# A change to a kernel

A Trainium2 kernel in raw Bass. Each change is traced through the code before it is run; then its result is given, and at the end why.

## The inputs

From the reference program:

~~~python
D_MODEL = 1024
BATCH = 1
SEQ = 256
DEPTH = 2
HEAD_DIM = 64
N_HEADS = D_MODEL // HEAD_DIM
SB_HEADS = N_HEADS // 4
DIL_HEADS = N_HEADS - SB_HEADS
DIL_PATTERNS = ((128, 1), (512, 4), (2048, 16))
DIL_GROUP_HEADS = DIL_HEADS // len(DIL_PATTERNS)
OUT_WIDTH = (SB_HEADS + DIL_GROUP_HEADS) * HEAD_DIM
BLOCK = 128
N_BUCKETS = 32
MAX_DISTANCE = 2048
D_FF = 2816
RWKV_HEAD = 64
RWKV_HEADS = D_MODEL // RWKV_HEAD
D_DECAY_LORA = 64
D_AAA_LORA = 64
D_GATE_LORA = 160
NORM_EPS = 1e-6
GN_EPS = 64e-5
NEG_INF = -1e30
N_EVEN = (DEPTH + 1) // 2
N_ODD = DEPTH // 2
GRID_W = 64
CTX_LEN = 256
Q_BLOCK = 128
ROPE_THETA = 10000.0
EPS = 1e-6
N_MOD = 6
N_BRANCH = 3
CONV_DIM = 512
CONV_WIDTH = 31
MLA_HEADS = 8
MLA_Q_RANK = 384
MLA_KV_RANK = 256
MLA_NOPE = 64
MLA_ROPE = 32
MLA_V = 64
MLA_QK = MLA_NOPE + MLA_ROPE
GQA_HEADS = 8
GQA_KV_HEADS = 2
GQA_HEAD_DIM = 64
GQA_GROUP = GQA_HEADS // GQA_KV_HEADS
FFN_CONV_WIDTH = 3
MLA_SCALE = MLA_QK ** -0.5
def setup_inputs(seed=0):
    out = dict(first_inputs(seed))
    for name, value in second_inputs(seed + 1).items():
        if name != "x":
            out[name + "_2"] = value
    return out
def setup_inputs(seed=0):
    import zlib
    import numpy as np
    out = dict(_drawn_inputs(seed))
    spreads = {}
    factors = {'attn_q_norm': 7.578,
     'attn_k_norm': 7.41,
     'rw_w1': 8.0,
     'rw_w2': 8.0,
     'rw_a1': 3.104,
     'rw_a2': 3.08,
     'rw_kk': 5.546,
     'rw_lnx_g': 2.925,
     'rw_lnx_b': 8.0,
     'ctx_2': 4.494,
     'b_mod_2': 5.698,
     'g_norm1_2': 8.0,
     'g_norm2_2': 3.517,
     'b_gate_2': 8.0,
     'conv_dw_b_2': 8.0,
     'conv_ln_g_2': 8.0,
     'conv_ln_b_2': 8.0,
     'g_q_a_2': 8.0,
     'w_q_b_2': 3.815,
     'g_kv_a_2': 8.0,
     'g_mla_q_2': 8.0,
     'g_mla_k_2': 8.0,
     'g_gqa_q_2': 8.0,
     'g_gqa_k_2': 8.0,
     'ffn_dw_b_2': 8.0}
    for name, (base, spread) in spreads.items():
        noise = np.random.default_rng([zlib.crc32(name.encode()), seed]).standard_normal(out[name].shape)
        drawn = base * np.exp(spread * noise) if base else spread * noise
        out[name] = __import__('jax').numpy.asarray(drawn.astype(out[name].dtype))
    for name, factor in factors.items():
        out[name] = (out[name] * factor).astype(out[name].dtype)
    return out
~~~

## The kernel

This version passes the check below. Parts that the changes do not touch are left out, as marked.

~~~python
from contextlib import ExitStack
import concourse.bass as bass
import concourse.mybir as mybir
import numpy as np
F32 = mybir.dt.float32
F32R = mybir.dt.float32r
BF16 = mybir.dt.bfloat16
ALU = mybir.AluOpType
ACT = mybir.ActivationFunctionType
AX_X = mybir.AxisListType.X
P = 128
D = 1024
KT = D // P
S = 256
# ... lines 15 to 36 left out
QUARTERS = 4
RING = 3
BLOCKS = 16
# ... lines 40 to 142 left out
class Weights:
# ... lines 144 to 146 left out
    def take(self, blocks=1):
        t, b = divmod(self.n, BLOCKS)
        if b == 0:
            self.pe.wait_ge(self.loaded[t % RING], 16 * (t // RING + 1))
            self.pending = t > 0
        self.n += blocks
        return self.ring[:, t % RING, b * P:(b + blocks) * P]
    def used(self, mm):
        if self.pending:
            mm.then_inc(self.freed, 1)
            self.pending = False
    def skip(self):
        self.n += -self.n % BLOCKS
def build(nc, d, out, ffn_tiles, stream_tiles):
    tiles = d["weights"].shape[0]
    ctx = ExitStack()
    with ctx:
# ... lines 164 to 187 left out
        def parts(name, at, *shape):
            return nc.alloc_sbuf_tensor_at(name, [P, *shape], F32R, offset=arena_at + 4 * at)
# ... lines 190 to 199 left out
        ps = ctx.enter_context(nc.psum_tensor("ps", [P, 8, 512], F32))
# ... lines 201 to 228 left out
        merged_parts = [parts("merged_high", 14336, 4, S), parts("merged_low", 10240, 4, S)]
# ... lines 230 to 262 left out
        LORA_TILE = ffn_tiles[2] + FTILES
# ... lines 264 to 267 left out
        T_first = [carve(16384 + 1024 * c, RW_HEADS, HD, parts=HD) for c in range(NT)]
# ... lines 269 to 283 left out
        root_parts = nc.alloc_sbuf_tensor_at("root_parts", [P, S], F32R, offset=rstd_at + 4 * 768)[0:ROOTS, :]
        qk_root = [std[0:ROOTS, i, 0:S] for i in range(2)]
        qk_inverse = [rstd[0:ROOTS, i, 0:S] for i in range(2)]
# ... lines 287 to 292 stand in the diff
        mod_part = carve(8192, 2 * MOD_GROUP, 2)
        gp = [carve(4096 + 1032 * i, 4, S + 2) for i in range(2)]
        tc = [carve(6160 + 1024 * i, 4, S) for i in range(2)]
# ... lines 296 to 325 left out
        STREAMS = [dict(i=0, x=cx, cond=1, layer=0, slot=0, rope=False, full=True, ready="c_ready", need=0),
                   dict(i=1, x=x[:], cond=0, layer=0, slot=S, rope=True, full=True, ready="x_ready", need=6),
                   dict(i=2, x=cx, cond=1, layer=1, slot=0, rope=False, full=False, ready="c_ready", need=2),
                   dict(i=3, x=x[:], cond=0, layer=1, slot=S, rope=True, full=True, ready="x_ready", need=8)]
        NORMS = {0: 6, 1: 8, 2: 10, 3: 11}
        FULL = {0: 0, 1: 1, 3: 2}
        HEADS = MH + GH
# ... lines 333 to 339 stand in the diff
            halves_first += len(t["halves"])
            t["ends"] = dict(enumerate((2, 4, 6, 8, 10, 11, 12, 14, 16, 18, 20) if t["full"] else (2, 3, 4, 5)))
            if t["full"]:
                t["ends"].update({19 + p: 22 + 2 * p for p in range(12)})
            t["mm"] = mm_first
            mm_first += MM_STREAM if t["full"] else MM_KEYS
        loaded = [sem(f"tile_loaded{i}") for i in range(RING)]
        mod_in = [sem(f"mod_loaded{i}") for i in range(2)]
# ... lines 348 to 354 stand in the diff
            gn_sum gn_mean gn_sq bonus_gated y_ready
            c_ready cond_in cond_ready mod_used mod_done w_high w_low h_high h_low half_high half_low half_used stream_h_high stream_h_low up_used conv_done silu_ready in_sq in_ss in_std in_normed glu_gated glu_in glu_sum glu_sq glu_ss glu_std glu_norm part_high part_low branch_sum
            mq_sq mq_ss q_summed mk_sq mk_ss mk_std mk_normed rot_m_done rot_used roped at_s at_max at_e at_p at_t at_pt at_o""".split()
# ... lines 358 to 361 left out
        def _(sp):
# ... lines 363 to 381 left out
            def behind_ffn(n):
                refill(ffn_tiles[n], min(FTILES, tiles - RING - ffn_tiles[n]), s["w_low"], 2 * n * FTILES + 2, 2)
            def behind_others(first, last):
                refill(first, last - first, s["freed"], first + 1, 1)
            def behind_halves(t):
                split = t["halves"]
# ... lines 388 to 398 left out
                upto = again
                while both(upto):
                    upto += 1
                refill(t["tile"] + again, upto - again, s["half_low"], t["half"] + split.index(2 * again) + 2, 2)
                return t["tile"] + upto
            for n in range(len(ffn_tiles)):
# ... lines 405 to 411 stand in the diff
            whole = out.rearrange("p (k t) -> p k t", k=KT)
            for q in range(QUARTERS):
                sp.wait_ge(s["x_ready"], 9 * QUARTERS + q + 1)
# ... lines 415 to 417 left out
        def _(pool):
            nc.gpsimd.memset(zero_row[:], 0.0).then_inc(s["zero_set"], 1)
            def ffn(n):
                if n == 0:
                    pool.wait_ge(s["const_loaded"], 16)
                if n == MOD_FFNS - 1:
                    pool.wait_ge(s["y_ready"], 1)
# ... lines 425 to 461 left out
            for p in range(QUARTERS):
                ms = slice(2 * p, 2 * p + 2)
                pool.wait_ge(s["mm_evac"], mm0 + 24 + p)
                nc.gpsimd.tensor_tensor(rw_bonus[:, ms, :], rw_bonus[:, ms, :], rw_g[:, ms, :], ALU.mult).then_inc(s["bonus_gated"], 1)
# ... lines 466 to 477 left out
        def _(pe):
# ... lines 479 to 507 left out
            def project_out(kt, rhs):
                for p in range(4):
# ... lines 510 to 513 left out
                    mm.then_inc(s["proj_ready"], 1)
            def ffn(n, h_need, ahead=None):
# ... lines 516 to 545 left out
                def first_gate():
                    for m in range(2):
                        pe.wait_ge(s["w_high"], 2 * u0 + m + 1)
                        into = ps[:, 0, m * S:(m + 1) * S]
# ... lines 550 to 565 left out
                def plain_gate():
                    into = [ps[:, 0, m * S:(m + 1) * S] for m in range(2)]
# ... lines 568 to 594 left out
                def down(t, i, buf, j, last=False):
# ... lines 596 to 600 left out
                    for r, m in order:
# ... lines 602 to 607 left out
                        opens = plain and isinstance(j, int) and j == r == m % 2 == 0
# ... lines 609 to 660 left out
            halves = [0]
            def split_block():
                opens = w.n % (BLOCKS // 2) == 0
                if opens:
                    pe.wait_ge(s["half_low"], halves[0] + 1)
                    w.pending = w.pending or w.n % BLOCKS == 0
                    halves[0] += 1
                b = w.n % (BLOCKS // 2) * P
                w.n += 1
                high, low = [half_parts[:, (halves[0] - 1) % 3, part, b:b + P] for part in range(2)]
                return high, low, opens
            def three(into, pairs_of_parts, opens, start, stop):
                for n, (stationary, moving) in enumerate(pairs_of_parts):
                    mm = pe.matmul(into, stationary, moving, start=start and n == 0, stop=stop and n == 2, skip_group_check=True)
                    if n == 0:
                        w.used(mm)
                    if n == 1 and opens:
                        mm.then_inc(s["half_used"], 1)
                return mm
# ... lines 680 to 682 left out
            def split_row():
                high, _, opens = split_block()
# ... lines 685 to 689 left out
            def split_one(blocks, among=None):
                free_bank()
                for m in blocks:
                    for k in range(KT):
                        high, low, opens = split_block()
# ... lines 695 to 703 left out
            def split_opening(i, filler=True):
                for m in range(2):
                    into = ps[:, mm_n[0] % 4, m * S:(m + 1) * S]
                    if m == 0:
                        free_bank()
                    blocks = [split_block() for _ in range(KT)]
# ... lines 710 to 716 left out
                    for k, (high, low, opens) in enumerate(blocks):
                        mm = pe.matmul(into, low, stream_high[:, k, :], start=False, stop=False, skip_group_check=True)
                        if opens:
                            mm.then_inc(s["half_used"], 1)
# ... lines 721 to 726 left out
            def attention():
# ... lines 728 to 739 left out
                mm.then_inc(s["sb_z"], 1)
# ... lines 741 to 743 left out
                def sums(i):
                    for m in range(6):
                        if m % 2 == 0:
                            pe.wait_ge(s["qk_sq"], 3 * i + m // 2 + 1)
# ... lines 748 to 756 left out
                pe.wait_ge(s["sb_neg"], 1)
# ... lines 758 to 761 left out
                pe.wait_ge(s["qk_normed"], 3)
                pe.wait_ge(s["sb_sp"], 1)
# ... lines 764 to 768 left out
                mm.then_inc(s["sb_cum"], 1)
                def value(g, steps):
                    for k in steps:
                        high, low, opens = split_row()
# ... lines 773 to 775 left out
                    if k == KT - 1:
                        mm.then_inc(s["v_ready"], 1)
# ... lines 778 to 783 left out
                pe.wait_ge(s["sb_arg"], 1)
# ... lines 785 to 793 left out
                def scores(js):
# ... lines 795 to 797 left out
                    for g in range(3):
                        for part in range(2):
                            for j in js:
                                at, r, hh = 1 + 3 * ((j + 1) % 2) + g, rows_of(j), GROUP * g + j
                                q, k = qk[r, 4 + hh // 2, :], qk[r, 10 + hh // 2, :]
                                if part == 0:
                                    pe.matmul(ps[:, at, 0:P], q[:, 0:P], k[:, 0:P], start=True, stop=True)
                                    continue
# ... lines 806 to 808 left out
                def turn(j):
                    pe.wait_ge(s["dl_p"], j + 1)
                    for g in range(3):
                        for c in range(3):
                            cols = slice(c * P, (c + 1) * P)
                            mm = pe.transpose(ps[:, 1 + 3 * ((j + 1) % 2) + g, cols], logit[:, j % 2, g, cols], C("ident"))
                    mm.then_inc(s["dl_t"], 1)
                def weigh(js):
                    for j in js:
                        pe.wait_ge(s["dl_pt"], j + 1)
                    for g in range(3):
                        for tt in range(NT):
                            for j in js:
                                o, c = ps[rows_of(j), 7, (j // 2) * S:(j // 2 + 1) * S], S + (GROUP * g + j) * HD
                                mm = pe.matmul(o[:, tt * P:S], val[:, tt, c:c + HD], probT[:, j % 2, g, tt * S:(S, SBW)[tt]], start=(g == tt == 0),
                                               stop=(g == 2 and tt == 1), skip_group_check=True)
                                if g == 2 and tt == 1:
                                    mm.then_inc(s["dl_o"], 1)
                pe.wait_ge(s["v_evac"], 1)
                pe.wait_ge(s["qk_normed"], 6)
# ... lines 829 to 841 left out
                pe.wait_ge(s["v_evac"], 2)
                weigh((0, 1))
                warm(0, 3)
                pe.wait_ge(s["sb_w"], 1)
                for two in ((0, 1), (2, 3)):
                    for tt in range(NT):
                        for i in two:
                            o = ps[rows_of(i), 0, (i // 2) * S:(i // 2 + 1) * S]
                            mm = pe.matmul(o[:, tt * P:S], val[:, tt, i * HD:(i + 1) * HD], z_abs[:, i, tt * S:(S, SBW)[tt]], start=(tt == 0), stop=(tt == 1),
                                           skip_group_check=True)
                mm.then_inc(s["sb_o"], 1)
                turn(2)
                turn(3)
# ... lines 855 to 861 stand in the diff
                        blocks = [split_block() for _ in range(4)]
                        if p or m:
                            for k, (high, low, opens) in enumerate(blocks):
                                xh, xl = [v[:, k, :] for v in merged_parts]
                                mm = three(into, ((high, xh), (high, xl), (low, xh)), opens, k == 0, k == 3)
# ... lines 867 to 873 stand in the diff
                            mm = pe.matmul(into, low, merged_parts[0][:, k, :], start=False, stop=False, skip_group_check=True)
                            if opens:
# ... lines 876 to 882 stand in the diff
                mm0 = mm_n[0]
                rows = [slice(0, HD), slice(HD, P)]
                heads = [[(2 * b + p % 2, p // 2) for p in range(4)] for b in range(NB)]
                in_turn = (0, 2, 1, 3)
                column = lambda m, half=0: slice(m * P + half * HD, m * P + P if half is None else m * P + (half + 1) * HD)
# ... lines 888 to 893 left out
                def narrow():
# ... lines 895 to 898 left out
                    for k in range(KT):
                        mm = pe.matmul(ps[:, 5, 0:S], w.take(), x[:, k, :], start=(k == 0), stop=(k == KT - 1))
                        w.used(mm)
                    mm.then_inc(s["mm_ready"], 2)
                    mm_n[0] += 2
                def widen_loras():
                    pe.wait_ge(s["mm_evac"], mm0 + 2)
                    for p in range(4):
                        if p == 3:
                            pe.wait_ge(s["mm_evac"], mm0 + 3)
                        for m in range(2):
                            block = w.take()
                            for half, bank in ((0, mm_n[0] % 4), (1, 4 + p)):
                                mm = pe.matmul(ps[:, bank, m * S:(m + 1) * S], block[rows[half]], lora[rows[half], 0, :], start=True, stop=True)
                            w.used(mm)
# ... lines 914 to 916 left out
                def widen_pair(src, rows, among=None):
                    pe.wait_ge(s["mm_evac"], mm_n[0] - 3)
                    for m in range(2):
                        for k, n in enumerate(rows):
                            mm = pe.matmul(ps[:, mm_n[0] % 4, m * S:(m + 1) * S], w.take()[0:n, :], src[0:n, k, :],
                                           start=(k == 0), stop=(k == len(rows) - 1))
                            w.used(mm)
                            if among is not None:
# ... lines 925 to 927 left out
                def project(i, p, halfway=None):
                    for m in range(2):
                        for k in range(KT):
                            if p == 0:
                                mixed_quarter(i, m, k)
                            mm = pe.matmul(ps[:, mm_n[0] % 4, m * S:(m + 1) * S], w.take(), mixed[i][:, k, :], start=(k == 0), stop=(k == KT - 1))
# ... lines 934 to 1071 left out
                def outputs(c, g):
                    pe.wait_ge(s["rw_us"], 2 * c + g + 1)
                    for n, two in enumerate(both_halves(g)):
                        for b, p, m, half in two:
                            pe.matmul(ps[rows[half], g, at(m)], Us[:, column(m, half)], Arb[c][b][:, p], start=(n == 0), stop=False, skip_group_check=True)
                        for b, p, m, half in two:
                            mm = pe.matmul(ps[rows[half], g, at(m)], rw_v[:, c, column(m, half)], Ark[c][b][:, p], start=False, stop=(c == 0),
                                           skip_group_check=True)
# ... lines 1080 to 1083 left out
                def state_update():
                    pe.wait_ge(s["rw_us"], 2)
                    for g in range(2):
                        for two in both_halves(g):
                            for b, p, m, half in two:
                                pe.matmul(ps[rows[half], 2, m * HD:(m + 1) * HD], b_tok[:, column(m, half)], Us[:, column(m, half)], start=True, stop=False,
                                          skip_group_check=True)
# ... lines 1091 to 1156 left out
                    widen_pair(g_lora, (P, P))
                pe.wait_ge(s["mm_evac"], mm_n[0] - 3)
                warm(mm_n[0] % 4, 1)
# ... lines 1160 to 1181 stand in the diff
                for m, rows in widths:
                    for k in range(kt):
                        mm = pe.matmul(ps[rows, mm_n[0] % 4, m * S:(m + 1) * S], w.take()[:, 0:rows.stop - rows.start], rhs(k),
                                       start=(k == 0), stop=(k == kt - 1))
                        w.used(mm)
# ... lines 1187 to 1195 left out
            def stream(t):
# ... lines 1197 to 1199 left out
                if i == 3:
                    latent_key_sums(STREAMS[2])
# ... lines 1202 to 1209 left out
                wv = [split_block() for _ in range(KT)]
                for tt in range(NT):
                    for k, (high, low, opens) in enumerate(wv):
                        xh, xl = [v[:, k, tt * P:(tt + 1) * P] for v in (stream_high, stream_low)]
                        mm = three(ps[:, mm_n[0] % 4, tt * S:tt * S + P], ((xh, high), (xl, high), (xh, low)), opens and tt == 0, k == 0, k == KT - 1)
# ... lines 1215 to 1336 left out
                def gate_blocks(first, last):
                    for at in range(first, last):
                        m, k = divmod(at, KT)
                        high, low, opens = split_block()
# ... lines 1341 to 1373 left out
                def branch(number, moving, behind=None):
                    pe.wait_ge(s["part_low"], 7 * n + number)
                    for p in range(4):
                        pe.wait_ge(s["mm_evac"], mm_n[0] - 3)
                        for m in range(2):
                            for k in range(4):
                                high, low, opens = split_block()
# ... lines 1381 to 1390 left out
                def out_product(p, m, k, block, opens):
                    high, low = block[0:2]
                    xh, xl = [v[:, k, :] for v in branch_parts]
                    into = ps[:, (mm_n[0] + p) % 4, m * S:(m + 1) * S]
# ... lines 1395 to 1403 left out
                for q in (2, 3):
# ... lines 1405 to 1407 left out
                    if q == 3:
                        mm.then_inc(s["half_used"], 1)
                    for k in (2 * q, 2 * q + 1):
                        mm = out_product(0, 1, k, lower[k], False)
                mm.then_inc(s["proj_ready"], 1)
                for p in range(1, 4):
# ... lines 1414 to 1418 left out
                    mm.then_inc(s["proj_ready"], 1)
# ... lines 1420 to 1433 left out
        def _(actv):
# ... lines 1435 to 1437 left out
            def squares(src, need, into):
                count = need[1]
                for p in range(QUARTERS):
# ... lines 1441 to 1444 left out
                    a(into[:, 2 * p:2 * p + 2, :], src[:, 2 * p:2 * p + 2, :], ACT.Square).then_inc(s["sq_ready"], 1)
# ... lines 1446 to 1532 left out
            halves = [0]
            def high_halves(t, upto):
                while halves[0] < t["half"] + upto:
                    u = halves[0]
# ... lines 1537 to 1543 stand in the diff
            def attention():
                t = FIRST
                for q in range(QUARTERS):
                    actv.wait_ge(s["h_ready"], QUARTERS + q + 1)
                    a(stream_high[:, 2 * q:2 * q + 2, :], h[:, 2 * q:2 * q + 2, :], ACT.Copy).then_inc(s["stream_h_high"], 1)
                def pair(p):
                    high_halves(t, 2 * p + 4)
                    if p >= 2:
                        actv.wait_ge(s["mm_ready"], p + 1)
                        a(sq_pair[:, p - 2, :], ps[:, p % 4, :], ACT.Square).then_inc(s["qk_sq"], 1)
# ... lines 1554 to 1577 left out
                actv.wait_ge(s["sb_z"], 1)
                a(z_abs, ps[:, 4:8, 0:SBW], ACT.Abs, scale=SCALE).then_inc(s["sb_abs"], 1)
                high_halves(t, 9)
                actv.wait_ge(s["sb_abs"], 1)
                link(a(z_abs, z_abs, ACT.Exp, scale=-1.0))
                pair(3)
                a(z_log, z_abs, ACT.Ln, bias=1.0).then_inc(s["sb_log"], 1)
# ... lines 1585 to 1589 left out
                high_halves(t, 19)
# ... lines 1591 to 1593 left out
                high_halves(t, 21)
                actv.wait_ge(s["v_ready"], 1)
                a(val[:, :, 0:512], ps[:, 0:2, :], ACT.Copy).then_inc(s["v_evac"], 1)
                actv.wait_ge(s["sb_arg"], 1)
                a(z_abs, z_log, ACT.Exp).then_inc(s["sb_w"], 1)
                take_bias(2)
                take_bias(3)
                high_halves(t, 23)
# ... lines 1602 to 1604 left out
                high_halves(t, 25)
                exponentials(1)
                turned(0)
                high_halves(t, 26)
                actv.wait_ge(s["v_ready"], 2)
                a(val[:, 0, 512:1024], ps[:, 0, :], ACT.Copy)
                a(val[:, 1, 512:1024], ps[:, 7, :], ACT.Copy).then_inc(s["v_evac"], 1)
                turned(1)
                exponentials(2)
# ... lines 1614 to 1623 stand in the diff
                def evac(dst, func, bias=0.0, last=True, rows=P, m=None, incs=1):
                    actv.wait_ge(s["mm_ready"], mm_n[0] + 1)
                    src = ps[0:rows, mm_n[0] % 4, :]
                    src = src.rearrange("p (m t) -> p m t", m=2) if m is None else src[:, m * S:(m + 1) * S]
# ... lines 1628 to 1767 left out
                a(y[:, 4:8, P:S], ps[:, 1, :].rearrange("p (m t) -> p m t", m=4), ACT.Copy).then_inc(s["rw_ys2"], 1)
                for p in range(4):
# ... lines 1770 to 1780 stand in the diff
                def step(j, buf, i, t, first=False):
                    def side_out(side, need, done):
# ... lines 1783 to 1794 left out
                ahead = STREAMS[t["i"] + 1] if t["i"] < 2 else None
# ... lines 1796 to 1816 left out
            def ahead(t):
                bank = mm_n[0] - t["mm"]
                if bank in t["ends"]:
                    high_halves(t, min(t["ends"][bank] + 2, 20 if bank <= 10 and t["full"] else len(t["halves"])))
            def stream(t):
                i, full, slot, l = t["i"], t["full"], t["slot"], t["layer"]
                def evac(dst, func=ACT.Copy, bias=0.0, last=True, rows=slice(0, P), cols=slice(0, 512), fold=2, square=None, squared=None, gain=None):
# ... lines 1824 to 1828 left out
                    if square is not None:
# ... lines 1830 to 1993 left out
        def _(dve):
            link = Link(dve, s["dve_step"])
            tt, ts, stt = nc.vector.tensor_tensor, nc.vector.tensor_scalar, nc.vector.scalar_tensor_tensor
# ... lines 1997 to 2003 left out
            def splitter(n):
# ... lines 2005 to 2020 left out
                def normed_low():
                    for q in range(QUARTERS):
                        ks = slice(2 * q, 2 * q + 2)
                        dve.wait_ge(s["normed_high"], QUARTERS * n + q + 1)
                        minus(normed_parts[:, 1, ks, :], h[:, ks, :], normed_parts[:, 0, ks, :]).then_inc(s["normed_low"], 1)
# ... lines 2026 to 2062 left out
            def ffn(n, h_need, then=None, ahead=None):
# ... lines 2064 to 2154 left out
                for b in range(4):
# ... lines 2156 to 2162 left out
                    stt(out=xb, in0=ps[:, 4 + b, :], scalar=0.5, in1=xb, op0=ALU.mult, op1=ALU.add).then_inc(s["x_ready"], 1)
            def add_projection(n):
                for p in range(4):
                    dve.wait_ge(s["proj_ready"], 4 * n + p + 1)
# ... lines 2167 to 2172 left out
            halves = [0]
            def lows(t, upto):
                while halves[0] < t["half"] + upto:
                    u = halves[0]
                    tile, half = divmod(t["halves"][u - t["half"]], 2)
                    dve.wait_ge(s["half_high"], u + 1)
                    stt(out=half_parts[:, u % 3, 1, :], in0=ring[:, (t["tile"] + tile) % RING, half * HALF:(half + 1) * HALF], scalar=1.0,
                        in1=half_parts[:, u % 3, 0, :], op0=ALU.mult, op1=ALU.subtract).then_inc(s["half_low"], 1)
                    halves[0] += 1
            def inverse_parts(root, inverse):
                low = slice(32, ROOTS)
                link(nc.vector.reciprocal(inverse, root))
                link(nc.vector.tensor_copy(root_parts, inverse))
                stt(out=root_parts[low], in0=inverse[low], scalar=1.0, in1=root_parts[low], op0=ALU.mult, op1=ALU.subtract)\
# ... lines 2187 to 2190 left out
            def attention():
                t = FIRST
# ... lines 2193 to 2195 left out
                for q in range(QUARTERS):
                    ks = slice(2 * q, 2 * q + 2)
                    dve.wait_ge(s["stream_h_high"], q + 1)
                    stt(out=stream_low[:, ks, :], in0=h[:, ks, :], scalar=1.0, in1=stream_high[:, ks, :], op0=ALU.mult, op1=ALU.subtract)\
# ... lines 2200 to 2204 left out
                def normed(i):
                    for p in range(3):
# ... lines 2207 to 2209 left out
                        stt(out=v, in0=v, scalar=V("k_norm" if i else "q_norm"), in1=ps[:, 5 + p, :], op0=ALU.mult, op1=ALU.mult).then_inc(s["qk_normed"], 1)
                def logits(j):
# ... lines 2212 to 2215 left out
                    link(stt(out=L, in0=ps[:, b:b + 3, 0:SBW], scalar=SCALE, in1=bias[:, 3 * j:3 * j + 3, :],
# ... lines 2217 to 2221 left out
                def shares(j):
                    L = logit[:, j % 2]
                    dve.wait_ge(s["dl_e"], j + 1)
                    link(nc.vector.reciprocal(den[:, j % 2], den[:, j % 2]))
                    ts(L[:, :, 0:P], L[:, :, 0:P], den[:, j % 2, 0:1], None, ALU.mult)
# ... lines 2227 to 2235 stand in the diff
                dve.wait_ge(s["sb_abs"], 1)
                zp = ps[:, 4:8, 0:SBW]
                ts(z_sp, zp, SCALE, 0.0, ALU.mult, ALU.max)
                lows(t, 9)
                for i in range(SB_HEADS):
                    ins = stt(out=z_neg[:, i, :], in0=ps[:, 4 + i, 0:SBW], scalar=SCALE, in1=neg, op0=ALU.mult, op1=ALU.add)
                    if i == SB_HEADS - 1:
                        ins.then_inc(s["sb_neg"], 1)
                lows(t, 11)
                dve.wait_ge(s["sb_log"], 1)
                dve.wait_ge(s["sb_neg"], 1)
# ... lines 2247 to 2250 left out
                ins.then_inc(s["sb_sp"], 1)
# ... lines 2252 to 2256 left out
                dve.wait_ge(s["sb_cum"], 1)
                tt(z_log, z_neg, ps[:, 4:8, 0:SBW], ALU.subtract).then_inc(s["sb_arg"], 1)
# ... lines 2259 to 2276 left out
                merged_low(0, 0)
                merged_low(1, 7)
                nc.vector.memset(den, 0.0).then_inc(s["merged_ready"], 1)
# ... lines 2280 to 2282 left out
            def rwkv(mm0):
# ... lines 2284 to 2287 left out
                parts = lambda v, n: v.rearrange("p (n t) -> p n t", n=n)
# ... lines 2289 to 2336 left out
                tt(cum, cum, mid.unsqueeze(2).broadcast_to((P, 2 * KT, P + 1)), ALU.subtract).then_inc(s["rw_pow"], 1)
# ... lines 2338 to 2362 left out
                for p in range(4):
# ... lines 2364 to 2367 left out
                    stt(out=AR_a[:, n, :], in0=AR_a[:, n, :], scalar=-1.0, in1=grow[:, n, 0:P], op0=ALU.mult, op1=ALU.mult).then_inc(s["rw_ab"], 1)
# ... lines 2369 to 2397 left out
                def masks(n):
# ... lines 2399 to 2401 left out
                    tt(Arb[c][b], by[:, :, P:S], wide("upto"), ALU.mult).then_inc(s["rwA_masked"], 1)
                    dve.wait_ge(s["rwA"], 2 * n + 2)
                    tt(Aak[b], ky[:, :, 0:P], wide("above"), ALU.mult)
                    tt(Ark[c][b], ky[:, :, P:S], wide("upto"), ALU.mult).then_inc(s["rwA_masked"], 1)
                rows_of = [slice(SMALL * r, SMALL * (r + 1)) for r in range(P // SMALL)]
# ... lines 2407 to 2415 left out
                def solution(c):
                    for g in range(2):
                        dve.wait_ge(s["top_C"], 4 * c + 2 + g + 1)
                        nc.vector.tensor_copy(Tt[c][0:HD, 8 * g:8 * g + 8, HD:P], parts(ps[0:HD, 6 + g, :], 8)).then_inc(s["top_T"], 1)
# ... lines 2420 to 2422 left out
                def outputs(c, g):
                    dve.wait_ge(s["rw_y"], 2 * c + g + 1)
                    nc.vector.tensor_copy(y[:, 4 * g:4 * g + 4, c * P:(c + 1) * P], parts(ps[:, g, :], 4)).then_inc(s["rw_ys"], 1)
# ... lines 2426 to 2436 left out
                for half, r in enumerate(rows):
                    ins = tt(S0[r, :, half * HD:(half + 1) * HD], parts(ps[r, 2, :], KT), s_scale[r, :].unsqueeze(2).broadcast_to((HD, KT, HD)), ALU.mult)
# ... lines 2439 to 2450 left out
                for p in range(4):
                    dve.wait_ge(s["gn_sum"], p + 1)
                    stt(out=pair(y, p), in0=ps[:, 4 + p, :], scalar=-1.0 / HD, in1=pair(y, p), op0=ALU.mult, op1=ALU.add).then_inc(s["gn_mean"], 1)
                def gated(p):
# ... lines 2455 to 2461 stand in the diff
                for p in range(4):
                    dve.wait_ge(s["table_spread"], 6 + 5 + p)
                    link.wait()
                    for m in (2 * p, 2 * p + 1):
                        link.mark(stt(out=y[:, m, :], in0=y[:, m, :], scalar=V("lnx_g", m), in1=ps[:, 4 + p, (m % 2) * S:(m % 2 + 1) * S],
                                      op0=ALU.mult, op1=ALU.mult))
                    dve.wait_ge(s["bonus_gated"], p + 1)
                    link.wait()
# ... lines 2470 to 2475 stand in the diff
                sc = 24 + KT
                link(stt(out=gain_mod.unsqueeze(2), in0=mod[l][:, sc:sc + KT, cond:cond + 1], scalar=1.0,
                         in1=vec[:, VCOL["g_norm2"] + KT * l:VCOL["g_norm2"] + KT * l + KT].unsqueeze(2), op0=ALU.add, op1=ALU.mult))
# ... lines 2479 to 2483 left out
                for k in range(KT):
                    ins = stt(out=h[:, k, :], in0=src[:, k, :], scalar=gain_mod[:, k:k + 1], in1=rstd[:, 0, 0:S], op0=ALU.mult, op1=ALU.mult)
                    if k % 2 == 1:
                        ins.then_inc(s["h_scaled"], 1)
            def conv_ffn(n, t):
# ... lines 2489 to 2494 left out
                def step(j, buf, i, t, first=False):
                    def taps(side):
                        for tap, q in [(tap, 2 * side + m) for tap in range(3) for m in range(2)]:
                            f = (22 if q < 2 else 0) + 2 * j + q % 2
                            src = gp[buf][:, q, tap:tap + S]
                            if tap == 0:
                                link.mark(ts(tc[buf][:, q, :], src, col(f + w_at), col(f + b_at), ALU.mult, ALU.add))
                                continue
                            dve.wait_ge(link.sem, link.loop + link.n - 1 + (q % 2 if tap == 2 else 0))
                            ins = stt(out=tc[buf][:, q, :], in0=src, scalar=col(f + w_at + 44 * tap), in1=tc[buf][:, q, :],
# ... lines 2505 to 2511 left out
                    opens = first and t == 1
                    low(2 if opens else t, i)
                    dve.wait_ge(s["up_used"], at + j + 1)
                    taps(1)
                    if not opens:
# ... lines 2517 to 2584 left out
            def open_ahead(t):
# ... lines 2586 to 2588 left out
                for q in range(QUARTERS):
                    ks = slice(2 * q, 2 * q + 2)
                    tt(h[:, ks, :], scaled_x[:, ks, :], rstd[:, 1:2, 0:S].broadcast_to((P, 2, S)), ALU.mult).then_inc(s["h_scaled"], 1)
                shifted_low(t["layer"], t["cond"], 0, stream_high, stream_low, "stream_h_high", t["i"] + 1, "stream_h_low")
                lows(t, 2)
            def stream(t, mm):
# ... lines 2595 to 2616 left out
                def depthwise_conv(blocks, taps=range(TAPS)):
                    for tap in taps:
                        for b in blocks:
# ... lines 2620 to 2623 left out
                            dve.wait_ge(link.sem, link.n - len(blocks) + 1 + (blocks.index(b) if tap == TAPS - 1 else 0))
# ... lines 2625 to 2705 left out
                def row_max(j):
# ... lines 2707 to 2709 left out
                    stt(out=m, in0=m, scalar=-1.0, in1=q_scale[:, 2 * j:2 * j + 2], op0=ALU.mult, op1=ALU.mult).then_inc(s["at_max"], 1)
# ... lines 2711 to 2773 left out
                nc.vector.memset(rden, 0.0).then_inc(s["merged_ready"], 1)
                for p in range(4):
# ... lines 2776 to 2778 left out
                    dve.wait_ge(s["proj_ready"], 4 * (2 + n) + p + 1)
# ... lines 2780 to 2833 left out
def pack_weights(a):
    out, ffn_tiles, stream_tiles = [], [], []
    def at_ffn():
        ffn_tiles.append(sum(len(b) for b in out) // BLOCKS)
# ... lines 2838 to 2857 left out
    for l, full in ((0, True), (0, True), (1, False), (1, True)):
# ... lines 2859 to 2887 left out
def kernel(**inputs):
# ... lines 2889 to 2893 left out
    weights, ffn_tiles, stream_tiles = pack_weights(a)
# ... lines 2895 to 2905 left out
~~~

## The check

Each version is built for the chip and then run in the instruction-level simulator with its race detector on. The run must end, and the outputs must be finite and agree with the reference within bounds. A version can fail by a data race, a semaphore race, a deadlock, NaN or inf, wrong values, a read of memory that it has not written, or a refusal by the build. The simulator fills memory that was never written with NaN and refuses most reads of bytes that still belong to an earlier tile.

## Change 1, to the kernel above

~~~diff
--- before.py
+++ after.py
@@ -287,6 +287,7 @@
         gn_square = carve(16416, KT, S)
         spread = [parts("spread_table", 2048, D)[0:ROOTS, :], parts("spread_ones", 20480, D)[0:ROOTS, :]]
         y = h
+        y_parts = [parts("y_high_home", 4096, KT, S), parts("y_low_home", 6144, KT, S)]
         mod_w = [carve(4096, MOD_GROUP, D), carve(11752, MOD_GROUP, D)]
         cond_row = [carve(7168, D), carve(17896, D)]
         mod_prod = carve(14824, MOD_GROUP, D)
@@ -333,7 +334,8 @@
         MM_STREAM, MM_KEYS = 43, 8
         mm_first = 8 + 27
         FIRST = dict(halves=[*range(28)], half=0, tile=ffn_tiles[0] + FTILES)
-        halves_first = len(FIRST["halves"])
+        CLOSE = dict(halves=[*range(8)], half=len(FIRST["halves"]), tile=ffn_tiles[3] - 4, full=False)
+        halves_first = len(FIRST["halves"]) + len(CLOSE["halves"])
         for t in STREAMS:
             t["halves"] = [*range(20), *range(25, 69)] if t["full"] else [*range(5)]
             t["half"], t["tile"] = halves_first, stream_tiles[t["i"]]
@@ -348,7 +350,7 @@
         NAMES = """freed const_loaded x_loaded gate_scaled normed_high normed_low squares_added zero_set act_step dve_step pool_step
             sq_ready ss_ready std_ready h_ready x_ready gate_ready up_ready gate_used act_ready last_act down_done bank_done h_scaled
             mm_ready mm_evac proj_ready side_in bias_mm bias_row bias_out bias_ready flip_ready flip_used
-            v_ready v_evac qk_sq qk_normed merged_high merged_low sb_z sb_abs sb_log sb_sp sb_neg sb_cum sb_arg sb_w sb_o merged_ready
+            v_ready v_evac qk_sq qk_normed mixed_high mixed_low sb_z sb_abs sb_log sb_sp sb_neg sb_cum sb_arg sb_w sb_o merged_ready
             dl_s dl_max dl_e dl_p dl_t dl_pt dl_o out_done
             kept_h mix_ready rw_pow rw_decay rw_factor rw_factors rw_sq table_ss table_sqrt table_inverse table_spread rw_r_out rw_rk rw_side bonus_sum bonus_done
             bonus_biased rw_turned rw_v_turned rwA rwA_copied rwA_masked rw_ab diag_kept small_done small_zero small_spread top_B top_Bs top_C top_T rw_x rw_xs rw_u rw_us rw_y rw_s rw_ys rw_ys2 rw_s0
@@ -405,7 +407,7 @@
                 behind_ffn(n)
                 after = ffn_tiles[n] + FTILES
                 upto = ffn_tiles[n + 1] if n + 1 < len(ffn_tiles) else tiles - RING
-                for t in [FIRST] * (n == 0) + [t for t in STREAMS if after <= t["tile"] < upto]:
+                for t in [FIRST] * (n == 0) + [CLOSE] * (n == 2) + [t for t in STREAMS if after <= t["tile"] < upto]:
                     behind_others(after, t["tile"])
                     after = behind_halves(t)
                 behind_others(after, upto)
@@ -855,7 +857,7 @@
                 pe.wait_ge(s["dl_pt"], 3)
                 warm(4, 3)
                 weigh((2, 3))
-                pe.wait_ge(s["merged_low"], 1)
+                pe.wait_ge(s["mixed_low"], 1)
                 for p in range(4):
                     for m in range(2):
                         into = ps[:, p, m * S:(m + 1) * S]
@@ -867,7 +869,7 @@
                             continue
                         for k, (high, low, opens) in enumerate(blocks):
                             if k % 2 == 0:
-                                pe.wait_ge(s["merged_high"], k // 2 + 1)
+                                pe.wait_ge(s["mixed_high"], k // 2 + 1)
                             mm = pe.matmul(into, high, merged_parts[0][:, k, :], start=(k == 0), stop=False, skip_group_check=True)
                             w.used(mm)
                         for k, (high, low, opens) in enumerate(blocks):
@@ -876,7 +878,7 @@
                                 mm.then_inc(s["half_used"], 1)
                         for k, (high, low, opens) in enumerate(blocks):
                             if k % 2 == 0:
-                                pe.wait_ge(s["merged_low"], k // 2 + 1)
+                                pe.wait_ge(s["mixed_low"], k // 2 + 1)
                             mm = pe.matmul(into, high, merged_parts[1][:, k, :], start=False, stop=(k == 3), skip_group_check=True)
                     mm.then_inc(s["proj_ready"], 1)
             def rwkv():
@@ -1160,22 +1162,32 @@
                 spread_pairs((0, 1, 2))
                 pe.wait_ge(s["mm_evac"], mm_n[0])
                 warm(mm_n[0] % 4, 3)
-                for q in range(3):
-                    pe.wait_ge(s["y_ready"], q + 1)
+                for q in range(QUARTERS):
+                    pe.wait_ge(s["mixed_high"], 2 + q + 1)
                     if q == 1:
                         spread_pairs((3,))
-                    for m in range(KT):
-                        for k in (2 * q, 2 * q + 1):
-                            mm = pe.matmul(ps[:, m // 2, (m % 2) * S:(m % 2 + 1) * S], w.take(), y[:, k, :], start=(k == 0 and m % 2 == 0), stop=False,
-                                           skip_group_check=True)
-                            w.used(mm)
-                pe.wait_ge(s["y_ready"], 4)
-                for m in range(KT):
-                    for k in (6, 7):
-                        mm = pe.matmul(ps[:, m // 2, (m % 2) * S:(m % 2 + 1) * S], w.take(), y[:, k, :], start=False, stop=(k == 7), skip_group_check=True)
-                        w.used(mm)
-                    if m % 2 == 1:
-                        mm.then_inc(s["proj_ready"], 1)
+                    for half in range(2):
+                        ms = range(4 * half, 4 * half + 4)
+                        blocks = [(m, k, *split_block()) for m in ms for k in (2 * q, 2 * q + 1)]
+                        into = lambda m: ps[:, m // 2, (m % 2) * S:(m % 2 + 1) * S]
+                        if q == half == 0:
+                            for m, k, high, low, opens in blocks:
+                                mm = pe.matmul(into(m), high, y_parts[0][:, k, :], start=(k == 0 and m % 2 == 0), stop=False, skip_group_check=True)
+                                w.used(mm)
+                            for m, k, high, low, opens in blocks:
+                                mm = pe.matmul(into(m), low, y_parts[0][:, k, :], start=False, stop=False, skip_group_check=True)
+                                if opens:
+                                    mm.then_inc(s["half_used"], 1)
+                            pe.wait_ge(s["mixed_low"], 2 + 1)
+                            for m, k, high, low, opens in blocks:
+                                pe.matmul(into(m), high, y_parts[1][:, k, :], start=False, stop=False, skip_group_check=True)
+                            continue
+                        pe.wait_ge(s["mixed_low"], 2 + q + 1)
+                        for m, k, high, low, opens in blocks:
+                            yh, yl = [v[:, k, :] for v in y_parts]
+                            mm = three(into(m), ((high, yh), (high, yl), (low, yh)), opens, k == 0 and m % 2 == 0, k == KT - 1)
+                            if k == KT - 1 and m % 2 == 1:
+                                mm.then_inc(s["proj_ready"], 1)
                 w.skip()
             def one(widths, kt, rhs):
                 pe.wait_ge(s["mm_evac"], mm_n[0] - 3)
@@ -1537,7 +1549,7 @@
                     tile, half = divmod(t["halves"][u - t["half"]], 2)
                     tile += t["tile"]
                     actv.wait_ge(loaded[tile % RING], 16 * (tile // RING + 1))
-                    if u >= 3:
+                    if u >= 3 and (t is not CLOSE or u - t["half"] >= 3):
                         actv.wait_ge(s["half_used"], u - 1)
                     a(half_parts[:, u % 3, 0, :], ring[:, tile % RING, half * HALF:(half + 1) * HALF], ACT.Copy).then_inc(s["half_high"], 1)
                     halves[0] += 1
@@ -1614,10 +1626,10 @@
                 exponentials(3)
                 turned(2)
                 actv.wait_ge(s["sb_o"], 1)
-                a(merged_parts[0][:, 0:2, :], ps[:, 0, :].rearrange("p (m t) -> p m t", m=2), ACT.Copy).then_inc(s["merged_high"], 1)
+                a(merged_parts[0][:, 0:2, :], ps[:, 0, :].rearrange("p (m t) -> p m t", m=2), ACT.Copy).then_inc(s["mixed_high"], 1)
                 turned(3)
                 actv.wait_ge(s["dl_o"], GROUP)
-                a(merged_parts[0][:, 2:4, :], ps[:, 7, :].rearrange("p (m t) -> p m t", m=2), ACT.Copy).then_inc(s["merged_high"], 1)
+                a(merged_parts[0][:, 2:4, :], ps[:, 7, :].rearrange("p (m t) -> p m t", m=2), ACT.Copy).then_inc(s["mixed_high"], 1)
                 high_halves(t, 28)
             def rwkv(h_need):
                 mm0 = mm_n[0]
@@ -1770,11 +1782,22 @@
                     actv.wait_ge(s["gn_mean"], p + 1)
                     a(gn_square[:, 2 * p:2 * p + 2, :], y[:, 2 * p:2 * p + 2, :], ACT.Square).then_inc(s["gn_sq"], 1)
                 evac(rw_g[:, 0:2, :], ACT.Copy)
+                high_halves(CLOSE, 3)
                 actv.wait_ge(s["table_ss"], 4)
                 a(head_root, ps[0:ROOTS, 4, 0:S], ACT.Sqrt, bias=GN_EPS, scale=1.0 / HD).then_inc(s["table_sqrt"], 1)
                 evac(rw_g[:, 2:4, :], ACT.Copy)
                 evac(rw_g[:, 4:6, :], ACT.Copy)
                 evac(rw_g[:, 6:8, :], ACT.Copy)
+                def high_outputs(q):
+                    actv.wait_ge(s["y_ready"], q + 1)
+                    a(y_parts[0][:, 2 * q:2 * q + 2, :], y[:, 2 * q:2 * q + 2, :], ACT.Copy).then_inc(s["mixed_high"], 1)
+                high_outputs(0)
+                high_outputs(1)
+                high_halves(CLOSE, 4)
+                high_outputs(2)
+                high_halves(CLOSE, 6)
+                high_outputs(3)
+                high_halves(CLOSE, 8)
             def conv_ffn(n, t):
                 base, at = n * FPAIRS, (n - 4) * FPAIRS
                 high, _ = splitter(n)
@@ -2227,9 +2250,9 @@
                     ts(L[:, :, P:SBW], L[:, :, P:SBW], den[:, j % 2, 1:2], None, ALU.mult).then_inc(s["dl_p"], 1)
                 def merged_low(i, bank):
                     ms = slice(2 * i, 2 * i + 2)
-                    dve.wait_ge(s["merged_high"], i + 1)
+                    dve.wait_ge(s["mixed_high"], i + 1)
                     stt(out=merged_parts[1][:, ms, :], in0=ps[:, bank, :].rearrange("p (m t) -> p m t", m=2), scalar=1.0, in1=merged_parts[0][:, ms, :],
-                        op0=ALU.mult, op1=ALU.subtract).then_inc(s["merged_low"], 1)
+                        op0=ALU.mult, op1=ALU.subtract).then_inc(s["mixed_low"], 1)
                 lows(t, 6)
                 distance_bias()
                 lows(t, 8)
@@ -2455,7 +2478,13 @@
                     dve.wait_ge(s["gn_sq"], p + 1)
                     dve.wait_ge(s["mm_evac"], mm0 + 24 + p)
                     link.mark(tt(pair(y, p), pair(y, p), pair(rw_g, p), ALU.mult))
+                def low_outputs(q):
+                    ks = slice(2 * q, 2 * q + 2)
+                    dve.wait_ge(s["mixed_high"], 2 + q + 1)
+                    stt(out=y_parts[1][:, ks, :], in0=y[:, ks, :], scalar=1.0, in1=y_parts[0][:, ks, :], op0=ALU.mult, op1=ALU.subtract)\
+                        .then_inc(s["mixed_low"], 1)
                 gated(0)
+                lows(CLOSE, 3)
                 dve.wait_ge(s["table_sqrt"], 4)
                 inverse_parts(head_root, head_inverse)
                 gated(1)
@@ -2470,6 +2499,10 @@
                     tt(pair(y, p), pair(y, p), pair(rw_bonus, p), ALU.add).then_inc(s["y_ready"], 1)
                     if p < 2:
                         gated(p + 2)
+                    low_outputs(p)
+                    if p in (1, 2):
+                        lows(CLOSE, 3 + p)
+                lows(CLOSE, 8)
                 first_low(3)
                 add_projection(1)
             def mod_norm(n, src, l, cond):
~~~

### Trace

1. Hunks in order.
- `y_parts`: two F32R views at arena words 4096 and 6144, `KT*S` = 2048 words each, so 4096..8192.
- `CLOSE`: 8 halves, `half` 28, `tile` `ffn_tiles[3] - 4`. Stream halves now start at 36.
- `merged_high/low` semaphores renamed `mixed_high/low`; their users in PE, ACT and DVE attention are renamed.
- SP: `[CLOSE] * (n == 2)` joins the refill plan.
- PE `rwkv`: the output projection into banks 0..3 uses `split_block` halves and `y_parts`, with incs of `half_used` and `proj_ready`.
- ACT: the `half_used` wait is skipped for the first three CLOSE halves; `high_outputs` and `high_halves(CLOSE, ...)` are added.
- DVE: `low_outputs` and `lows(CLOSE, ...)` are added.

2. Weight order. The old loop took q, then m in 0..7, then k in (2q, 2q+1). The new one takes q, half, m in 4*half..4*half+3, then the same two k. Block 0 is (m0,k0), block 8 is (m4,k0), block 63 is (m7,k7). The sequence is identical, and 64 blocks make 4 tiles or 8 halves. Packing needs no change.

3. Does CLOSE start on a tile boundary? `w.skip()` at the end raises the question. Visible counts: three projections of 64 blocks, `widen_loras` 8, four `widen_pair(g_lora, (P, P))` at 4 each, and a narrow part partly left out. With 27 results (12 + 8 + 4 + 3), the narrow part would be the other 3 results, 24 blocks in all. The sum 192 + 8 + 16 + 24 = 240 is 15 tiles. That agrees with `ffn_tiles[3] - 4`, though part of the count rests on lines left out.

4. Half counters. Attention takes 28 halves: 16 for q/k, 8 for v, 4 for the output. PE, ACT and DVE all enter CLOSE at 28. ACT writes 28, 29, 30 into slots 1, 2, 0 without a `half_used` wait. Halves 25..27 were read by PE before it produced the rwkv results that ACT has already consumed through `mm_ready`, so order exists. Half 31 takes slot 1 and waits for `half_used` 30. The 30th increment comes with the opening block of half 29, after every matmul of half 28 including the `y_parts[1]` pass. Stream half 36 waits for 35, which means half 34 has opened and half 33, its slot's prior owner, is finished.

5. Can the handshake cycle? PE q=0 needs `mixed_high` 3, `half_low` 29 and then `mixed_low` 3; ACT has halves 28..30 done and DVE `lows(CLOSE, 3)` precedes `inverse_parts`. ACT half 31 needs half 29 opened, which needs `mixed_low` 3 from `low_outputs(0)`. DVE p=1 waits for `mixed_high` 4, issued by ACT before half 31. ACT halves 32 and 33 need halves 30 and 31 opened, which need `mixed_low` 4 and `half_low` 32, both given at DVE p=1. DVE p=3 needs `table_spread` from `spread_pairs((3,))`, issued by PE at q=1 behind `mixed_high` 4, then `mixed_high` 6 after ACT half 33. The last halves follow in `lows(CLOSE, 8)`. No cycle appears.

6. Loads. ACT half 30 needs tile T+1, which takes the slot of T-2, freed by the first matmul of T-1. Under step 3, T-1 holds the 16 `widen_pair` blocks for g. `high_halves(CLOSE, 3)` stands after `evac(rw_g[:, 0:2, :])`, so that matmul has been issued. The body of `behind_halves` is partly left out, but its visible refill waits on `half_low`, matching readers ACT and DVE.

7. Accumulation. Each bank holds two m columns. `start` is set only for k=0 and even m, before the odd m of that bank; the odd m then overwrites where bits are clear, as the Trainium skill's PSUM page states for `first_mm`. Bank 0's start comes at m=0, bank 1's at m=2, banks 2 and 3 in half 1. The low and `y_parts[1]` passes follow without start. `proj_ready` gets four incs at k=7, odd m, one per bank. Arithmetic holds.

8. Operands. `y_parts` are F32R, written by ACT Copy and DVE `stt`, and paired with `half_parts` in the form attention already uses. DVE reads `y` after its own write by way of `y_ready`, ACT, then `mixed_high`, so the read is ordered by semaphores. `mixed_high` and `mixed_low` reach 6, each from one engine.

9. Who else owns words 4096..8192? `mod_w = [carve(4096, MOD_GROUP, D), carve(11752, ...)]`, `cond_row = [carve(7168, D), carve(17896, D)]`, `mod_prod = carve(14824, ...)`. From 11752 to 14824 is 3072, so `MOD_GROUP` is 3. `mod_w[0]` is then 4096..7168 and `cond_row[0]` 7168..8192: together exactly the two `y_parts`. `gp` at 4096 belongs to the later conv FFNs.

10. When do those owners write? Pool's `ffn` begins with `if n == MOD_FFNS - 1: pool.wait_ge(s["y_ready"], 1)`. `y_ready` is raised only by rwkv's DVE loop, so this fits the FFN after rwkv, n=3. That wait is the printed release of the arena to modulation work, and the diff leaves it at 1. Formerly `y_ready` 1 sufficed, since the projection read `y` in `h`. Now, after `y_ready` 1, ACT writes `y_parts[0][:, 0:2, :]` at 4096, DVE writes 6144, and PE reads both until the final k=7 matmul.

11. Does something else hold back those writers? Beside the `y_ready` wait, Pool's printed rwkv tie is `bonus_gated`, raised before `y_ready`. Nothing printed makes Pool wait for `proj_ready` or `mixed_low`. The SP tile loop as printed holds no `mod_w` load. The lines that issue the `mod_w` and `cond_row` transfers are left out, so a stronger gate there cannot be excluded. If the transfers follow Pool's wait, they land in 4096..8192 together with ACT and DVE writes and PE reads. Here such a DMA needs a semaphore wait to be ordered behind them.

12. Weighing. Counters, accumulation and handshakes close. The exposed place is `y_parts` over `mod_w[0]` and `cond_row[0]`, with an unchanged release at `y_ready` 1 while the new tiles live until the projection ends. A data race there is the likeliest first failure; a tile misalignment giving wrong values is second. The forecast is a race, with doubt left by the unseen transfer lines.

Verdict before the run: it fails with a data race (chance of passing: 40 in 100).

### Result

The version passed the check. It also gave the right result on a Trainium2 chip.

## Why change 1 passed

A near version deadlocked:

~~~text
DeadlockException: Deadlock detected!
simulate(): machine quiescent with 44 timeline(s) still parked — deadlock:
  core 0 I-14862: parked on SemWait { wait: SyncWait { sync_type: semaphore, id: 219, ant_name: Some("half_used"), wait_mode: sem_ge_imm, wait_value: Some(29), wait_reg: None }, receive_overhead_ns: 8 }
  core 0 I-18306: parked on SemWait { wait: SyncWait { sync_type: semaphore, id: 217, ant_name: Some("half_high"), wait_mode: sem_ge_imm, wait_value: Some(31), wait_reg: None }, receive_overhead_ns: 7 }
[cut]
~~~

From that version to this one:

~~~diff
--- before.py
+++ after.py
@@ -1550,5 +1550,5 @@
                     tile += t["tile"]
                     actv.wait_ge(loaded[tile % RING], 16 * (tile // RING + 1))
-                    if u >= 3:
+                    if u >= 3 and (t is not CLOSE or u - t["half"] >= 3):
                         actv.wait_ge(s["half_used"], u - 1)
                     a(half_parts[:, u % 3, 0, :], ring[:, tile % RING, half * HALF:(half + 1) * HALF], ACT.Copy).then_inc(s["half_high"], 1)
~~~

The weakest place is ACT's first three CLOSE halves, which `high_halves(CLOSE, 3)` copies before `high_outputs(0)`. `CLOSE` starts at half 28, and under the plain guard half 30 waits for `half_used` 29. That count is raised only when PE runs the low pass of half 28, behind `pe.wait_ge(s["mixed_high"], 2 + q + 1)`, which is 3 at q = 0. ACT raises that value in `high_outputs(0)`, later on its own queue, so ACT would wait for itself.

The near version's message shows this: one timeline parked on `half_used` 29, and one on `half_high` 31, which by the code is DVE's `lows(CLOSE, 3)` at half 30. The message names instruction ids, not engines.

`if u >= 3 and (t is not CLOSE or u - t["half"] >= 3)` removes that wait. Reuse stays ordered. Halves 28, 29 and 30 take slots 1, 2 and 0 from halves 25, 26 and 27, which PE read in attention. ACT has already passed `evac(rw_g[:, 0:2, :])`, which waits for `mm_ready` of later matmuls, and the Trainium skill's TensorE page states that matmuls complete in program order. From half 31 the wait returns: `half_used` 30 comes at half 29, after half 28's last matmul. The deciding cycle comes from the code and the message.

The trace in hindsight. Steps 10 and 12 went wrong. The overlap in step 9 is real: `mod_w[0]` and `cond_row[0]` cover the words of `y_parts`. Step 10 then took `pool.wait_ge(s["y_ready"], 1)` as the release of those words. That wait stands on Pool; no printed line makes it the gate of a transfer into 4096..8192. Step 11 conceded that the transfers are unseen, yet step 12 ranked the race first. The printed lines support an overlap, not an unordered write. The gate of those transfers is not printed; the run reported no race, and the right chip result does not show which line orders them.

Step 12's second candidate, misalignment, is absent by the result; step 3's 240 blocks fit it. Steps 4 and 5 hold, but step 5 started with halves 28 to 30 "done" and did not say that without the exemption half 30 would close a cycle.

To carry over. When a staged ring is extended into a new phase, test each early slot wait against what its own engine must still issue before the reader can advance; if the wait is dropped, find the other wait that proves the old reader finished. An address overlap counts as a race only once the other writer's gate is traced.
